# A change to a kernel

A Trainium2 kernel in raw Bass. Each change is traced through the code before it is run; then its result is given, and at the end why.

## The inputs

From the reference program:

~~~python
D_MODEL = 1024
BATCH = 1
SEQ = 256
DEPTH = 2
N_MEM = 256
D_FF = 2816
EPS = 1e-6
GLA_HEADS = 4
GLA_DK = D_MODEL // 2 // GLA_HEADS
GLA_DV = D_MODEL // GLA_HEADS
GLA_GATE_RANK = 16
GLA_GATE_TAU = 16.0
GLA_CHUNK = 64
MLA_HEADS = 8
MLA_Q_RANK = 384
MLA_KV_RANK = 256
MLA_NOPE = 128
MLA_ROPE = 64
MLA_DV = 128
ROPE_BASE = 10000.0
Q_BLOCK = 128
MEM_HEADS = 4
MEM_DH = 128
MEM_Q_WIDTH = MEM_HEADS * MEM_DH
MIX_WIDTH = D_MODEL + MEM_Q_WIDTH
GLA_WIDTHS = (GLA_HEADS * GLA_DK, GLA_HEADS * GLA_DK, GLA_HEADS * GLA_DV,
              GLA_GATE_RANK, GLA_HEADS * GLA_DV, MEM_Q_WIDTH)
GLA_IN = sum(GLA_WIDTHS)
GLA_SPLITS = tuple(int(c) for c in np.cumsum(GLA_WIDTHS)[:-1])
MLA_WIDTHS = (MLA_Q_RANK, MLA_KV_RANK, MLA_ROPE, MEM_Q_WIDTH)
MLA_IN = sum(MLA_WIDTHS)
MLA_SPLITS = tuple(int(c) for c in np.cumsum(MLA_WIDTHS)[:-1])
N_GLA = (DEPTH + 1) // 2
N_MLA = DEPTH // 2
RET_HEADS = 4
RET_QK_DIM = 128
RET_V_DIM = 256
MLSTM_HEADS = 4
MLSTM_QK_DIM = 128
def setup_inputs(seed=0):
    out = dict(first_inputs(seed))
    for name, value in second_inputs(seed + 1).items():
        if name != "x":
            out[name + "_2"] = value
    return out
def setup_inputs(seed=0):
    import zlib
    import numpy as np
    out = dict(_drawn_inputs(seed))
    spreads = {}
    factors = {'ffn1_norm': 3.849,
     'ffn2_norm': 5.106,
     'mix_norm': 2.693,
     'mem_norm': 8.0,
     'memq_norm': 8.0,
     'memk_norm': 8.0,
     'gla_b_alpha': 2.801,
     'gla_out_norm': 5.767,
     'mla_q_norm': 8.0,
     'mla_kv_norm': 8.0,
     'mla_qn_norm': 8.0,
     'mla_qr_norm': 8.0,
     'mla_kn_norm': 8.0,
     'mla_kr_norm': 8.0,
     'b_merge_2': 8.0,
     'conv_b_2': 8.0,
     'ret_norm_g_2': 26.29,
     'mlstm_norm_g_2': 190.991}
    for name, (base, spread) in spreads.items():
        noise = np.random.default_rng([zlib.crc32(name.encode()), seed]).standard_normal(out[name].shape)
        drawn = base * np.exp(spread * noise) if base else spread * noise
        out[name] = __import__('jax').numpy.asarray(drawn.astype(out[name].dtype))
    for name, factor in factors.items():
        out[name] = (out[name] * factor).astype(out[name].dtype)
    return out
~~~

## The kernel

This version passes the check below. Parts that the changes do not touch are left out, as marked.

~~~python
from contextlib import ExitStack
import numpy as np
import concourse.bass as bass
from concourse import mybir
F32 = mybir.dt.float32
F32R = mybir.dt.float32r
BF16 = mybir.dt.bfloat16
U32 = mybir.dt.uint32
ACT = mybir.ActivationFunctionType
ALU = mybir.AluOpType
AX_X = mybir.AxisListType.X
P = 128
# ... lines 13 to 65 left out
for _group in ((("ones", 128), ("ident", 128)),
               (("ones_half", 128), ("rope_swap", 128), ("chunk_scan", 1024), ("gla_mask", 256), ("causal", 384), ("cos_m", 256),
# ... lines 68 to 77 left out
def steps(*names):
    at = {name: i + 1 for i, name in enumerate(names)}
    return lambda name, n=0: n * len(names) + at[name]
def build(nc, d_slots, d_x, d_mem, d_params, d_params2, d_consts, d_lngb, d_out):
    with ExitStack() as ctx:
# ... lines 83 to 91 left out
        in_hi = sb("in_hi", [P, 12, T], F32R)
        in_lo = sb("in_lo", [P, 12, T], F32R)
# ... lines 94 to 98 left out
        ws = sb("ws", [P, 9 * 2048])
# ... lines 100 to 104 left out
        ps = ctx.enter_context(nc.psum_tensor("ps", [P, 8, 512], F32))
        def const(name):
            o, w = CONSTS[name]
            return consts[:, o:o + w]
# ... lines 109 to 131 left out
        def bcast(ap, n):
            return ap.unsqueeze(1).to_broadcast([ap.shape[0], n, ap.shape[1]])
        def flat(v):
            return v.rearrange("p a b -> p (a b)")
        ones, ones_half, ident = const("ones"), const("ones_half"), const("ident")
# ... lines 137 to 141 left out
        consts_set = sem("consts_set")
        evicted = sem("evicted")
# ... lines 144 to 157 left out
        rms_sq, rms_act, rms_pe, rms_dve = sem("rms_sq"), sem("rms_act"), sem("rms_pe"), sem("rms_dve")
        split_hi, split_lo = sem("split_hi"), sem("split_lo")
        gla_act, gla_dve, gla_pe, gla_turn = sem("gla_act"), sem("gla_dve"), sem("gla_pe"), sem("gla_turn")
        gla_stats, gla_ms, gla_log, gla_rstd = sem("gla_stats"), sem("gla_ms"), sem("gla_log"), sem("gla_rstd")
        att_act, att_dve, att_pe = ([sem(f"att_{e}{n}") for n in range(7)] for e in ("act", "dve", "pe"))
        att_masked, mla_sq = sem("att_masked"), sem("mla_sq")
        tok_sums, tok_log, tok_factor, tok_turned, tok_kept = (
            sem("tok_sums"), sem("tok_log"), sem("tok_factor"), sem("tok_turned"), sem("tok_kept"))
        mla_act, mla_dve, mla_pe, mla_turn = sem("mla_act"), sem("mla_dve"), sem("mla_pe"), sem("mla_turn")
# ... lines 167 to 185 left out
        def act_hi(act, c, r=0):
            j = c % RING
            act.wait_ge(raw_full[j], 16 * (c // RING + 1) + 16 * r)
            if c >= RING or not isinstance(r, int):
                act.wait_ge(slot_used, c - 2 + 3 * r)
            act.activation(whi[:, j], raw[:, j], ACT.Copy).then_inc(hi_ready, 1)
# ... lines 192 to 200 left out
        def pe_narrow(pe, j, k, at):
            w = whi[:, j, k * 256:k * 256 + P]
            pe.matmul(ps[:, 7, 0:T], w, in_hi[:, at], start=(k == 0), stop=False, skip_group_check=True)
            return pe.matmul(ps[:, 7, 0:T], w, in_lo[:, at], start=False, stop=(k == DT - 1), skip_group_check=True)
# ... lines 205 to 228 left out
        def pe_pair(pe, out, j, at=range(DT)):
            for m in range(2):
                for k in range(DT):
                    last = pe_weight(pe, out[:, m * T:(m + 1) * T], j, k * 256 + m * P, in_hi[:, at[k]], in_lo[:, at[k]],
                                     k == 0, k == DT - 1)
            return last
        def pe_pair_first(pe, out, j, at, ready):
            for k in range(DT):
                ready(k)
                for m in range(2):
                    last = pe_weight(pe, out[:, m * T:(m + 1) * T], j, k * 256 + m * P, in_hi[:, at[k]], in_lo[:, at[k]],
                                     k == 0 and m == 0, False)
            return last
        def pe_pairs_first(pe, outs, js, ready_hi, ready_lo):
            blocks = [(out[:, m * T:(m + 1) * T], j, m * P) for out, j in zip(outs, js) for m in range(2)]
            for k in range(DT):
# ... lines 245 to 251 left out
                for b, (out, j, o) in enumerate(blocks):
                    w = slice(k * 256 + o, k * 256 + o + P)
                    last = pe.matmul(out, whi[:, j, w], in_lo[:, k], start=False, stop=False, skip_group_check=True)
                    if k == DT - 1 and b % 2:
                        last.then_inc(slot_used, 1)
        def pe_wide_half(pe, out, j, g, t, at):
            a = slice(t * P, (t + 1) * P)
            for kk in range(4):
# ... lines 260 to 262 left out
                last = pe.matmul(out, in_lo[:, at[k], a], whi[:, j, w], start=False, stop=(k == DT - 1))
            return last
        def pe_wide(pe, outs, j, g, free=None, at=range(DT)):
            for t in range(2):
                if g == 0:
                    pe.wait_ge(evicted, free + t)
# ... lines 269 to 286 left out
        def dve_split(dve, n, src, hi, lo):
            dve.wait_ge(split_hi, n + 1)
            dve.tensor_tensor(lo, src, hi.bitcast(F32), ALU.subtract).then_inc(split_lo, 1)
        RA = steps("log", "factor")
        def act_rms_square(act, src, squares):
            act.activation(squares, src, ACT.Square).then_inc(rms_sq, 1)
        def act_rms_factor(act, n, sums, factor, dim, exact=False):
            act.wait_ge(rms_pe, n + 1)
            act.activation(factor, sums, ACT.Ln, scale=1.0 / dim, bias=eps[:, 0:1]).then_inc(rms_act, 1)
# ... lines 296 to 298 left out
            act.activation(factor, factor, ACT.Exp, scale=-0.5).then_inc(rms_act, 1)
# ... lines 300 to 310 left out
        def pool_squares(pool, n, ready, src, sq, step, done):
            first = n * (SQUARE_STEPS - 1)
            for i in range(4):
# ... lines 314 to 317 left out
                if i:
                    pool.wait_ge(step, first + 2 * i)
                    pool.tensor_tensor(sq[:, 0:2], sq[:, 0:2], v, ALU.add).then_inc(done if i == 3 else step, 1)
# ... lines 321 to 330 left out
        last_hi, last_lo = in_hi[:, 8:10], in_lo[:, 8:10]
# ... lines 332 to 415 left out
        def dve_tok_lo(dve, m, t):
            for h in range(2):
# ... lines 418 to 420 left out
                dve.tensor_tensor(in_lo[:, k, a], src, in_hi[:, k, a].bitcast(F32), ALU.subtract).then_inc(tok_lo, 1)
        def pe_tok_half(pe, out, w_hi, w_lo, t, pause=None, then=None):
            a, o = slice(t * P, (t + 1) * P), out[:, t * 256:(t + 1) * 256]
            for g in range(2):
# ... lines 425 to 430 left out
                for k in range(4 * g, 4 * g + 4):
                    w = slice(k * 256, k * 256 + 256)
                    last = pe.matmul(o, in_lo[:, k, a], w_hi[:, w], start=False, stop=(k == DT - 1), skip_group_check=True)
            return last
        def pe_first_pair(pe, outs, m, c, half):
            for t in range(2):
                a, o = slice(t * P, (t + 1) * P), outs[t]
                for g in range(2):
# ... lines 439 to 449 left out
                    for kk in range(4):
                        k, w = 4 * g + kk, slice(kk * 512, kk * 512 + 512)
                        last = pe.matmul(o, in_lo[:, k, a], w_hi[:, w], start=False, stop=(k == DT - 1), skip_group_check=True)
# ... lines 453 to 542 left out
        def dve_ffn_in(dve, f, gain, k):
            dve.wait_ge(fin_hi, DT * f + k + 1)
            dve.scalar_tensor_tensor(in_lo[:, k], x[:, k], par(gain, k), in_hi[:, k].bitcast(F32), ALU.mult, ALU.subtract)\
# ... lines 546 to 548 left out
        def act_first_squares(act):
            for i in range(4):
                act.activation(sq_ffn[:, 2 * i:2 * i + 2], x[:, 2 * i:2 * i + 2], ACT.Square).then_inc(first_sq, 1)
        def dve_first_sum(dve):
            dve.wait_ge(first_sq, 1)
            for i in range(1, 4):
# ... lines 555 to 557 left out
                dve.tensor_tensor(sq_ffn[:, 0:2], sq_ffn[:, 0:2], sq_ffn[:, 2 * i:2 * i + 2], ALU.add)\
# ... lines 559 to 675 left out
            if f in (3, 4):
                dve_first_lo(dve, FFN_END[f], 0)
            elif f < 3:
                dve_lo(dve, c + FFN_SLOTS, r3)
                dve_lo(dve, c + FFN_SLOTS + 1, r3)
        def dve_add(dve, i, slots, scale, then=None):
            for k in range(DT):
                if k == 6:
                    dve.wait_ge(slot_used, slots)
                elif k % 2 == 0:
                    dve.wait_ge(acc_bank, 3 * i + k // 2 + 1)
                dve.scalar_tensor_tensor(x[:, k], acc[:, k], scale, x[:, k], ALU.mult, ALU.add).then_inc(x_done, 1)
                if then is not None and k:
# ... lines 689 to 695 stand in the diff
        att_small = sb("att_small", [P, 7, 4, 8])
        def att_rows(n):
            return [att_small[:, n, i, 0:2 * ATT_HEADS[n]].rearrange("p (t h) -> p t h", t=2) for i in range(4)]
        def att_keys(n, t):
            return P if n in ATT_MLA and t == 0 else 2 * P
        def att_view(n, v):
            return v[:, 0:ATT_HEADS[n] * (384 if n in ATT_MLA else 512)].rearrange("p (h k) -> p h k", h=ATT_HEADS[n])
        def att_ps(n, b):
            return ps[:, b:b + ATT_HEADS[n], 0:384 if n in ATT_MLA else 512]
        def att_tile(n, v, t):
            return v[:, :, 0:256] if t else v[:, :, 256:256 + att_keys(n, 0)]
        def pe_scores(pe, n, b, products):
            for h in range(ATT_HEADS[n]):
                for t in range(2):
                    pairs = products(h, t)
                    for i, (q, k) in enumerate(pairs):
                        last = pe.matmul(att_tile(n, att_ps(n, b), t)[:, h], q, k[:, 0:att_keys(n, t)], start=(i == 0),
                                         stop=(i == len(pairs) - 1), skip_group_check=True)
# ... lines 714 to 722 stand in the diff
            last.then_inc(att_pe[n], 1)
        def pe_attend(pe, n, b, probs_t, value):
            out, src = banks(b, ATT_HEADS[n] // 2, ATT_HEADS[n], T), att_view(n, probs_t)
            pe.wait_ge(att_act[n], AA("copied"))
            for h in range(ATT_HEADS[n]):
                pe.matmul(out[:, h], value(h, 0), src[:, h, 0:T], start=True, stop=False, skip_group_check=True)
                o = out[:, h, P:T] if n in ATT_MLA else out[:, h]
                last = pe.matmul(o, value(h, 1), src[:, h, T:], start=False, stop=True, skip_group_check=True)
            last.then_inc(att_pe[n], 1)
        def dve_att_max(dve, n, b, probs):
            row_max, neg_max, _, _ = att_rows(n)
            src = att_ps(n, b)
            dve.wait_ge(att_pe[n], AP_("scores"))
            if n in ATT_MLA:
                dve.tensor_tensor(att_view(n, probs), src, bcast(const("causal"), ATT_HEADS[n]), ALU.add).then_inc(att_masked, 1)
                src = att_view(n, probs)
                dve.wait_ge(att_masked, ATT_MLA.index(n) + 1)
            for t in range(2):
                last = dve.tensor_reduce(row_max[:, t], att_tile(n, src, t), AX_X, ALU.max)
            last.then_inc(att_dve[n], 1)
            dve.wait_ge(att_dve[n], AD("max"))
            dve.tensor_scalar(neg_max, row_max, -ATT_SCALE[n], None, ALU.mult).then_inc(att_dve[n], 1)
        def act_att_exp(act, n, b, probs):
            _, neg_max, row_sum, _ = att_rows(n)
            out = att_view(n, probs)
            src = out if n in ATT_MLA else att_ps(n, b)
            act.wait_ge(att_dve[n], AD("neg"))
            for h in range(ATT_HEADS[n]):
                for t in range(2):
                    last = act.activation(att_tile(n, out, t)[:, h], att_tile(n, src, t)[:, h], ACT.Exp, scale=ATT_SCALE[n],
                                          bias=neg_max[:, t, h:h + 1], accum_out=row_sum[:, t, h:h + 1])
            last.then_inc(att_act[n], 1)
        def dve_att_scale(dve, n, probs):
            _, _, row_sum, row_rec = att_rows(n)
            dve.wait_ge(att_act[n], AA("exp"))
            dve.reciprocal(row_rec, row_sum).then_inc(att_dve[n], 1)
# ... lines 759 to 766 stand in the diff
        def act_att_parts(act, n, b, k0, at, m):
            act.wait_ge(att_pe[n], AP_("out"))
            act_split(act, banks(b, ATT_HEADS[n] // 2, ATT_HEADS[n], T)[:, k0:k0 + m], in_hi[:, at:at + m])
        def dve_att_parts(dve, n, sp, b, k0, at, m):
            dve_split(dve, sp, banks(b, ATT_HEADS[n] // 2, ATT_HEADS[n], T)[:, k0:k0 + m], in_hi[:, at:at + m], in_lo[:, at:at + m])
        def pe_out_part(pe, c, i, at, kk, ms):
            j = (c + i) % RING
            if kk == 0:
                pe.wait_ge(lo_ready, c + i + 1)
            a_hi, a_lo = in_hi[:, at[2 * i + kk]], in_lo[:, at[2 * i + kk]]
            for m in ms:
                last = pe_weight(pe, acc[:, m], j, kk * D + m * P, a_hi, a_lo, i == 0 and kk == 0 and m % 2 == 0, False)
            return last
        def pe_out_last(pe, c, at):
            i = WOUT_SLOTS - 1
            pe.wait_ge(lo_ready, c + i + 1)
            pe_acc_last(pe, (c + i) % RING, lambda kk: in_hi[:, at[2 * i + kk]], lambda kk: in_lo[:, at[2 * i + kk]])
        def pe_out(pe, c, i, at):
            pe.wait_ge(lo_ready, c + i + 1)
            pe_acc_slot(pe, (c + i) % RING, lambda kk: in_hi[:, at[2 * i + kk]], lambda kk: in_lo[:, at[2 * i + kk]])\
# ... lines 787 to 793 left out
        def dve_head_norm(dve, n, src, gain, factor):
            dve.wait_ge(rms_act, RA("factor", n))
            dve.scalar_tensor_tensor(src, src, par(gain), factor, ALU.mult, ALU.mult).then_inc(rms_dve, 1)
        mem, mem_y, mem_sq = view(6144, DT, T), view(8192, DT, T), view(14336, DT, T)
        mem_hi, mem_lo = in_hi[:, 0:DT], in_lo[:, 0:DT]
# ... lines 799 to 830 left out
        def pe_mem(pe, c, n, e):
            pe.wait_ge(mem_lo_ready, n + 1)
            for s in range(4):
                pe.wait_ge(lo_ready, c + s + 1)
                if s < 2:
                    if e + s >= 3:
                        pe.wait_ge(evicted, e + s - 2)
# ... lines 838 to 842 left out
        def act_mem(act, c, n, e):
            def evict(s):
# ... lines 845 to 849 left out
                if s < 2:
                    act.activation(flat(mem_k[:, 2 * s:2 * s + 2]), src, ACT.Copy).then_inc(evicted, 1)
                else:
                    act.activation(mem_v[:, s - 2], src, ACT.Copy).then_inc(evicted, 1)
            act_log_exp(act)
            for i in range(4):
                act.wait_ge(x_done, DT * 3 * n + 2 * i + 2)
                act.activation(sq_main[:, 2 * i:2 * i + 2], x[:, 2 * i:2 * i + 2], ACT.Square).then_inc(mix_sq, 1)
# ... lines 858 to 861 left out
            act.wait_ge(rms_dve, RMS_MIX[n] + 1)
# ... lines 863 to 871 left out
            act.wait_ge(evicted, e + 4)
            act_rms_square(act, flat(mem_k), memk_sq)
            act_log(act)
        def pool_mix_squares(pool, n):
            pool.wait_ge(mix_sq, 4 * n + 1)
            for i in range(1, 4):
# ... lines 878 to 880 left out
                pool.tensor_tensor(sq_main[:, 0:2], sq_main[:, 0:2], sq_main[:, 2 * i:2 * i + 2], ALU.add)\
                    .then_inc(mix_step if i < 3 else rms_sq, 1)
        def dve_mem(dve, c, n):
            dve_lo(dve, c + 2)
            dve_lo(dve, c + 3)
            dve.wait_ge(rms_act, RA("factor", RMS_MIX[n]))
            for k in range(DT):
                last = dve.scalar_tensor_tensor(y_main[:, k], x[:, k], par(f"mix_norm{n}", k), stat[:, :], ALU.mult, ALU.mult)
            last.then_inc(rms_dve, 1)
            dve_split(dve, SPLIT_MIX[n], y_main[:, 0:4], in_hi[:, 8:12], in_lo[:, 8:12])
# ... lines 891 to 895 left out
            dve_split(dve, SPLIT_MIX[n] + 1, y_main[:, 4:6], in_hi[:, 0:2], in_lo[:, 0:2])
            dve_split(dve, SPLIT_MIX[n] + 2, y_main[:, 6:8], in_hi[:, 2:4], in_lo[:, 2:4])
        def pe_mix_tile(pe, n, k):
            if k in (0, 4, 6):
                pe.wait_ge(split_lo, SPLIT_MIX[n] + {0: 1, 4: 2, 6: 3}[k])
        RMS_MIX, RMS_MEMK, RMS_MEMQ, RMS_KV, RMS_CQ = (0, 3), (1, 4), (2, 5), 6, 7
        RMS_CHUNK = 8
        SPLIT_MIX, SPLIT_MEMO = (0, 8), (6, 13)
        SPLIT_GLA, SPLIT_LAT = 3, 11
        SPLIT_B2, SPLITS2 = 19, 10
        E_MEM, E_IN, E_B2 = (0, 18), (4, 22), 27
        W_MEM, W_GLA, W_B2, W_LAYER2 = (0, 5), 1, 6, 8
        assert E_IN[0] + 14 == E_MEM[1] and E_IN[1] + MLA_IN_SLOTS == E_B2
        GA = steps("low", "abs", "exp", "log", "en", "e", "e_last", "e_b", "decay")
        GD = steps("z", "min", "scan", "d_ref", "qe", "ke", "d_last", "k1", "qi", "k2", "k3a", "k3b",
                   "k2b", "masked", "scores", "gated0", "gated1")
        GP = steps("z", "scores", "out")
# ... lines 913 to 929 left out
        w_alpha = const("w_alpha")
        def chunks(v):
            return v.rearrange("p (g c) -> p g c", c=GLA_C)
        def last_of(v, i):
            return chunks(v)[:, :, i:i + 1].to_broadcast([P, 16, GLA_C])
# ... lines 935 to 941 left out
        def pe_gla(pe):
            c = L0_IN
            def run(a, b):
                for s in range(a, b):
                    pe.wait_ge(lo_ready, c + s + 1)
                    pe.wait_ge(evicted, E_IN[0] + s - 3)
# ... lines 948 to 989 left out
            pe.wait_ge(gla_dve, GD("scores"))
            pe.wait_ge(evicted, E_IN[0] + S_R - 1)
# ... lines 992 to 1012 left out
            pe.wait_ge(evicted, E_MEM[1])
            pe.wait_ge(rms_dve, RMS_MEMQ[0] + 1)
            pe_scores(pe, 0, 4, lambda h, t: [(g_qm[:, h, t * P:(t + 1) * P], mem_k[:, h])])
            turn_out(1)
            pe.wait_ge(split_lo, SPLIT_GLA + 1)
            out(0, (0, 1, 4, 5))
            out(1, (0, 1, 4, 5))
            pe.wait_ge(split_lo, SPLIT_GLA + 3)
# ... lines 1021 to 1026 left out
            pe.wait_ge(split_lo, SPLIT_MEMO[0] + 1)
            pe_out(pe, L0_OUT, 4, GLA_OUT_AT)
            pe.wait_ge(split_lo, SPLIT_MEMO[0] + 2)
            pe_out_last(pe, L0_OUT, GLA_OUT_AT)
        def act_gla(act):
# ... lines 1032 to 1034 left out
            def copy(s, out, func=ACT.Copy):
# ... lines 1036 to 1038 left out
                act.activation(out, src if len(out.shape) == 2 else pair(src), func).then_inc(evicted, 1)
            def wide(s, q, t, out, func=ACT.Copy):
# ... lines 1041 to 1044 left out
                act.activation(out[:, t, 512 * (q % 2):512 * (q % 2) + 512], ps[:, 4 + (E_IN[0] + s + t - 1) % 3, :], func)\
                    .then_inc(evicted, 1)
# ... lines 1047 to 1057 left out
            act.wait_ge(gla_act, GA("exp"))
# ... lines 1059 to 1068 left out
            act.wait_ge(evicted, E_IN[0] + S_V - 1)
# ... lines 1070 to 1086 left out
            act.wait_ge(rms_dve, RMS_MEMQ[0] + 1)
# ... lines 1088 to 1115 left out
        def dve_gla(dve):
# ... lines 1117 to 1123 left out
            for h in range(HEADS):
                last = dve.tensor_scalar(g_z[:, h * T:(h + 1) * T], z_ps[:, h], par("b_alpha", h), None, ALU.add)
# ... lines 1126 to 1130 left out
            dve.tensor_tensor_scan(g_b, const("chunk_scan"), g_z, 0.0, ALU.mult, ALU.add).then_inc(gla_dve, 1)
# ... lines 1132 to 1136 left out
            dve.wait_ge(evicted, E_IN[0] + S_QM - 1)
# ... lines 1138 to 1168 left out
            dve.wait_ge(gla_pe, GP("scores"))
            dve.wait_ge(gla_dve, GD("k2b"))
            for h in range(HEADS):
                last = dve.copy_predicated(g_sc[:, h, 0:256], const("gla_mask").bitcast(U32), ps[:, h, 0:256])
# ... lines 1173 to 1194 left out
            dve.tensor_tensor(g_ms[:, :], g_ms[:, :], g_mv[:, :, 1], ALU.add).then_inc(gla_ms, 1)
            lo(13)
            def gated(t, pair_):
                dve.wait_ge(evicted, E_IN[0] + S_R + 2 * pair_ + t)
# ... lines 1199 to 1203 left out
            def out_lo(g):
                dve.wait_ge(split_hi, SPLIT_GLA + 1 + 2 * g)
                for d in range(2):
                    last = dve.scalar_tensor_tensor(gla_places(in_lo, g, d), gla_turned(g, d), par("gla_out", d),
                                                    gla_places(in_hi, g, d).bitcast(F32), ALU.mult, ALU.subtract)
                last.then_inc(split_lo, 1 + g)
# ... lines 1210 to 1227 left out
        MA = steps("v0", "v1")
        MP = steps("k0", "v0")
        MD = steps("kr_s", "kr_c", "kr_turned", "copy0", "copy1", "copy2", "copy3", "qr_s", "copy4", "qr_c", "qr_turned")
        MT = steps("kr", "qr")
        m_in = view(0, 10, T)
        m_qm, m_lat, m_kr = view(0, 4, T), view(1024, 6, T), view(1536, T)
        m_qn, m_qr, m_kn, m_v = view(2560, 8, T), view(4608, 4, T), view(5632, 8, T), view(7680, 2, 1024)
        m_lat_sq, m_lat_factor = view(9728, 6, T), view(11776, 3, T)
        m_qm_sq, m_qm_factor = view(13824, 1024), view(14848, 1024)
        m_sq, m_factor = [view(9728, 1024), view(10752, 1024)], [view(11776, 1024), view(12800, 1024)]
# ... lines 1238 to 1242 left out
        def pair_bank(n):
            return (0, 2, 6, 4, 6, 4)[n - 1]
        def pair_probs(n):
            if n < 3:
                return mem_probs[n - 1]
            return m_probs[(n - 1) % 2], m_probs_t[(n - 1) % 2]
        KV, KR, CQ = (0, 2, "mla_kv", 256), (2, 1, "kr", 64), (3, 3, "mla_q", 384)
        KV_AT, CQ_AT = (4, 5), (6, 7, 8)
        kv_sums, kr_sums, cq_sums = (ps[:, 7, 0:T], ps[:, 7, T:2 * T], ps[:, 6, 0:T])
        CHUNKS = [(flat(m_kn[:, 0:4]), "kn", 128), (flat(m_kn[:, 4:8]), "kn", 128), (flat(m_qr), "qr", 64),
                  (flat(m_qn[:, 0:4]), "qn", 128), (flat(m_qn[:, 4:8]), "qn", 128)]
        TOK = (0, 1, 3, 4)
        m_tok = view(14848, 1024), view(12800, 1024)
        tok_ms, tok_r = sb("tok_ms", [P, 4, 8]), sb("tok_r", [P, 4, 8])
        MLA_OUT_AT = (10, 11, 0, 1, 2, 3, 4, 5, 6, 7, 8, 9)
        memq_sums = banks(2, 2, 1024)
        def chunk_ps(i):
            return banks(4 + 2 * (i % 2), 2, 1024)
        def chunk_sums(i):
            return banks(2 * (i % 2), 2, 1024)
        def wait_chunk(engine, i):
            if i in (0, 5):
                engine.wait_ge(mla_pe, MP("v0" if i else "k0"))
            else:
                engine.wait_ge(slot_used, L1_UP + (None, 1, 2, 3, 4, None, 5)[i])
        def pe_mla(pe):
            c = L1_IN
            def run(a, b):
                for s in range(a, b):
                    pe.wait_ge(lo_ready, c + s + 1)
                    pe.wait_ge(evicted, E_IN[1] + s - 2)
                    pe_pair(pe, ps[:, 4 + (E_IN[1] + s) % 3, :], (c + s) % RING, MIX_AT).then_inc(slot_used, 1)
            pe.wait_ge(lo_ready, c + 1)
            pe.wait_ge(evicted, E_IN[1] - 2)
# ... lines 1277 to 1279 left out
            pe_head_norm(pe, RMS_MEMQ[1], m_qm_sq, memq_sums)
# ... lines 1281 to 1288 left out
            def chunk(i):
                out = chunk_ps(i)
                u = (0, 0, 1, 2, 3, 4, 4)[i]
                pe.wait_ge(lo_ready, c + u + 1)
                if i >= 2:
                    pe.wait_ge(mla_dve, MD(f"copy{i - 2}"))
                j = (c + u) % RING
                if i in TOK:
                    places = KV_AT if i < 2 else CQ_AT
                    for t in range(2):
                        o, a = out[:, t * 512:(t + 1) * 512], slice(t * P, (t + 1) * P)
                        for k, at in enumerate(places):
                            first = k * 1024 + 512 * i if i < 2 else k * 512
                            w = slice(first, first + 512)
                            pe.matmul(o, in_hi[:, at, a], whi[:, j, w], start=(k == 0), stop=False)
                            pe.matmul(o, in_hi[:, at, a], wlo[:, j, w], start=False, stop=False)
                            last = pe.matmul(o, in_lo[:, at, a], whi[:, j, w], start=False, stop=(k == len(places) - 1))
                elif i < 5:
                    for m in range(4):
                        for k, at in enumerate(CQ_AT):
                            last = pe_weight(pe, out[:, m * T:(m + 1) * T], j, (m * 3 + k) * P, in_hi[:, at], in_lo[:, at],
                                             k == 0, k == len(CQ_AT) - 1)
                else:
                    a = slice((i - 5) * P, (i - 4) * P)
                    for half in range(2):
                        o = out[:, half * 512:half * 512 + 512]
                        for k, at in enumerate(KV_AT):
                            w = slice(k * 1024 + half * 512, k * 1024 + half * 512 + 512)
                            pe.matmul(o, in_hi[:, at, a], whi[:, j, w], start=(k == 0), stop=False)
                            pe.matmul(o, in_hi[:, at, a], wlo[:, j, w], start=False, stop=False)
                            last = pe.matmul(o, in_lo[:, at, a], whi[:, j, w], start=False, stop=(k == 1))
                last.then_inc(mla_pe if i in (0, 5) else slot_used, 1)
            def sums(i):
                pe_head_norm(pe, RMS_CHUNK, m_sq[i % 2], chunk_sums(i), ones_half, (mla_sq, i + 1))
# ... lines 1323 to 1329 left out
            def scores(n):
                if n >= 3:
                    pe.wait_ge(split_lo, SPLIT_MEMO[1] + n - 2)
# ... lines 1333 to 1348 left out
                    return m_v[:, m, h * P:(h + 1) * P]
                pe_attend(pe, n, pair_bank(n), pair_probs(n)[1], value)
            def out(i, kk, ms=range(DT)):
                if kk == 0:
                    pe.wait_ge(split_lo, SPLIT_MEMO[1] + i + 1)
                return pe_out_part(pe, L1_OUT, i, MLA_OUT_AT, kk, ms)
            pe.wait_ge(rms_dve, RMS_MEMK[1] + 1)
            pe.wait_ge(rms_dve, RMS_MEMQ[1] + 1)
            scores(1)
            scores(2)
            pe.wait_ge(rms_sq, RMS_KV + 1)
            latent_sums(kv_sums, KV)
            latent_sums(kr_sums, KR).then_inc(rms_pe, 1)
            c = L1_IN
# ... lines 1363 to 1375 stand in the diff
            pe.wait_ge(rms_act, RA("log", RMS_CQ))
            chunk(1)
            attend(2)
            pe.wait_ge(split_lo, SPLIT_LAT + 2)
            chunk(2)
            pe.wait_ge(split_lo, SPLIT_MEMO[1] + 1)
            turn_chunk(0)
            chunk(3)
            pe.wait_ge(split_lo, SPLIT_MEMO[1] + 2)
            turn_chunk(1)
            pe.wait_ge(tok_kept, 1)
            sums(2)
            chunk(4)
            pe.wait_ge(tok_kept, 2)
            turn_chunk(3)
            pe.wait_ge(rms_act, RA("log", RMS_CHUNK))
            pe.wait_ge(rms_dve, RMS_CHUNK + 1)
            for i in range(2):
                last = pe.matmul(ps[:, i, :], const("rope_swap"), flat(m_qr)[:, 512 * i:512 * i + 512], start=True, stop=True)
            last.then_inc(mla_turn, 1)
            chunk(5)
            pe.wait_ge(mla_dve, MD("qr_s"))
            turn_chunk(4)
            chunk(6)
# ... lines 1400 to 1402 left out
            scores(3)
# ... lines 1404 to 1407 left out
            for n in range(3, 7):
                turn(n)
                if n < 6:
                    scores(n + 1)
# ... lines 1412 to 1414 left out
            pe.wait_ge(split_lo, SPLIT_MEMO[1] + 6)
            pe_out_last(pe, L1_OUT, MLA_OUT_AT)
        def act_mla(act):
            c = L1_IN
            def copy(s):
                act.wait_ge(slot_used, c + s + 1)
                act.activation(flat(m_in[:, 2 * s:2 * s + 2]), ps[:, 4 + (E_IN[1] + s) % 3, :], ACT.Copy).then_inc(evicted, 1)
            c = L1_UP
            def factor(i):
                q = TOK.index(i)
                act.wait_ge(tok_sums, q + 1)
                act.activation(tok_r[:, q], tok_ms[:, q], ACT.Ln, scale=1.0 / 128, bias=eps[:, 0:1]).then_inc(tok_log, 1)
                act.wait_ge(tok_log, q + 1)
                act.activation(tok_r[:, q], tok_r[:, q], ACT.Exp, scale=-0.5).then_inc(tok_factor, 1)
            def keep(i):
                act.wait_ge(tok_turned, TOK.index(i) + 1)
                act.activation(CHUNKS[i][0], chunk_sums(i), ACT.Copy, scale=par(CHUNKS[i][1])).then_inc(tok_kept, 1)
            def value(t):
                wait_chunk(act, 5 + t)
                act.activation(m_v[:, t], chunk_ps(5 + t), ACT.Copy).then_inc(mla_act, 1)
            def square(i):
                if i in TOK:
                    wait_chunk(act, i)
                    src = chunk_ps(i)
                else:
                    act.wait_ge(mla_dve, MD(f"copy{i}"))
                    src = CHUNKS[i][0]
                act.activation(m_sq[i % 2], src, ACT.Square).then_inc(mla_sq, 1)
            def exp(n):
                act_att_exp(act, n, pair_bank(n), pair_probs(n)[0])
            def turned(n):
                act_att_turned(act, n, pair_bank(n), pair_probs(n)[1])
            def parts(n):
                act_att_parts(act, n, pair_bank(n), 0, PAIR_AT[n - 1], 2)
            def latent_factor(n, groups):
                act.wait_ge(rms_pe, n + 1)
                for i, out, group in groups:
                    last = act.activation(m_lat_factor[:, i], out, ACT.Ln, scale=1.0 / group[3], bias=eps[:, 0:1])
                last.then_inc(rms_act, 1)
                act.wait_ge(rms_act, RA("log", n))
                i, m = groups[0][0], len(groups)
                act.activation(m_lat_factor[:, i:i + m], m_lat_factor[:, i:i + m], ACT.Exp, scale=-0.5).then_inc(rms_act, 1)
            c = L1_IN
            act_hi(act, c + 2)
            copy(0)
# ... lines 1460 to 1462 left out
            act.wait_ge(evicted, E_IN[1] + 2)
            act_rms_square(act, flat(m_qm), m_qm_sq)
# ... lines 1465 to 1467 left out
            act_hi(act, c + 5)
            copy(3)
            act.wait_ge(evicted, E_IN[1] + 4)
            act.wait_ge(rms_dve, RMS_MEMK[1] + 1)
            act_rms_square(act, m_lat[:, 0:3], m_lat_sq[:, 0:3])
            act_hi(act, c + 6)
            exp(1)
            latent_factor(RMS_KV, ((0, kv_sums, KV), (1, kr_sums, KR)))
            exp(2)
            act.wait_ge(rms_dve, RMS_KV + 1)
            act_split(act, m_lat[:, 0:2], in_hi[:, 4:6])
            copy(4)
            act.wait_ge(evicted, E_B2)
# ... lines 1481 to 1492 stand in the diff
            parts(2)
            factor(1)
            act_hi(act, c + 3)
            keep(0)
            square(2)
            act_hi(act, c + 4)
            square(3)
            keep(1)
            factor(3)
            act_rms_factor(act, RMS_CHUNK, chunk_sums(2), m_factor[0], CHUNKS[2][2])
            act_hi(act, c + 5)
            square(4)
            keep(3)
            factor(4)
# ... lines 1507 to 1510 left out
            exp(3)
            act_hi(act, L1_OUT + 2)
            for n in range(3, 7):
                turned(n)
                if n < 6:
                    exp(n + 1)
                parts(n)
                act_hi(act, L1_OUT + n)
            act_hi(act, L1_OUT + 7)
        def dve_mla(dve):
            c = L1_IN
            c = L1_UP
            def copy(i):
                wait_chunk(dve, i)
                dve.tensor_copy(CHUNKS[i][0], chunk_ps(i)).then_inc(mla_dve, 1)
            def norm(i):
                dve_head_norm(dve, RMS_CHUNK, CHUNKS[i][0], CHUNKS[i][1], m_factor[i % 2])
            def reduce(i):
                dve.wait_ge(mla_sq, i + 1)
                dve.tensor_reduce(tok_ms[:, TOK.index(i)], m_sq[i % 2].rearrange("p (g f) -> p g f", f=P), AX_X, ALU.add)\
                    .then_inc(tok_sums, 1)
            def scale_tok(i):
                q = TOK.index(i)
                dve.wait_ge(tok_factor, q + 1)
                if i > 2:
                    dve.wait_ge(tok_turned, 5 - i)
                dve.tensor_tensor(m_tok[i % 2].rearrange("p (g f) -> p g f", f=P),
                                  chunk_ps(i).rearrange("p (g f) -> p g f", f=P),
                                  tok_r[:, q].unsqueeze(2).to_broadcast([P, 8, P]), ALU.mult).then_inc(mla_dve, 1)
            def att_max(n):
                dve_att_max(dve, n, pair_bank(n), pair_probs(n)[0])
            def scale(n):
                dve_att_scale(dve, n, pair_probs(n)[0])
            def parts(n):
                dve_att_parts(dve, n, SPLIT_MEMO[1] + n - 1, pair_bank(n), 0, PAIR_AT[n - 1], 2)
            def latents(n, groups):
                dve.wait_ge(rms_act, RA("factor", n))
                for i, (k0, m, gain, _) in groups:
                    for k in range(m):
                        last = dve.scalar_tensor_tensor(m_lat[:, k0 + k], m_lat[:, k0 + k], par(gain, k), m_lat_factor[:, i],
                                                        ALU.mult, ALU.mult)
                last.then_inc(rms_dve, 1)
            c = L1_IN
            dve_lo(dve, c + 2)
            dve_head_norm(dve, RMS_MEMK[1], flat(mem_k), "memk1", memk_factor)
            dve_lo(dve, c + 3)
            dve_lo(dve, c + 4)
            dve_head_norm(dve, RMS_MEMQ[1], flat(m_qm), "memq1", m_qm_factor)
            dve_lo(dve, c + 5)
            att_max(1)
            att_max(2)
            dve_lo(dve, c + 6)
            latents(RMS_KV, ((0, KV), (1, KR)))
            scale(1)
            dve_split(dve, SPLIT_LAT, m_lat[:, 0:2], in_hi[:, 4:6], in_lo[:, 4:6])
# ... lines 1566 to 1573 stand in the diff
                r = slice(64 * i, 64 * i + 64)
                last = dve.tensor_tensor(m_kr2[r, i], m_kr[r], m_kr_t[r], ALU.add)
# ... lines 1576 to 1582 stand in the diff
            scale_tok(1)
            parts(2)
            copy(2)
            dve_lo(dve, c + 3)
            dve_lo(dve, c + 4)
            reduce(3)
            scale_tok(3)
            norm(2)
            reduce(4)
            dve.wait_ge(mla_turn, MT("qr"))
            dve.tensor_tensor(m_qr_t, banks(0, 2, 4, T), bcast(const("sin_m"), 4), ALU.mult).then_inc(mla_dve, 1)
            scale_tok(4)
            dve.tensor_tensor(m_qr, m_qr, bcast(const("cos_m"), 4), ALU.mult).then_inc(mla_dve, 1)
            dve.wait_ge(mla_dve, MD("qr_c"))
            dve.tensor_tensor(m_qr, m_qr, m_qr_t, ALU.add).then_inc(mla_dve, 1)
# ... lines 1598 to 1620 left out
        ones_row = ones[0:4, 0:1].to_broadcast([4, T])
# ... lines 1622 to 1695 left out
        def dve_head_lo(dve, n, sp, gain, k0, m, at):
            dve.wait_ge(split_hi, sp + 1)
            for k in range(k0, k0 + m):
                last = dve.scalar_tensor_tensor(in_lo[:, at + k - k0], head_turned(n, k), gain(k),
                                                in_hi[:, at + k - k0].bitcast(F32), ALU.mult, ALU.subtract)
            last.then_inc(split_lo, 1)
# ... lines 1702 to 1708 left out
        def dve_ln_add(dve, l, i, v, new, t, part):
            dve.scalar_tensor_tensor(v, v, DEEP_ALPHA, new, ALU.mult, ALU.add).then_inc(ln_sum, 1)
# ... lines 1711 to 1718 left out
        def dve_ln_tok(dve, l, which, t, stats, parts):
# ... lines 1720 to 1729 left out
            for h in range(2):
                v = x_tok[:, t, h]
                dve.wait_ge(ln_centred, 2 * q + h + 1)
                dve.scalar_tensor_tensor(v, v, ln_r[:, t:t + 1], b[:, h], ALU.mult, ALU.add).then_inc(y_done, 1)
        TD = steps(*(f"{s}{p}" for p in range(4) for s in ("cos", "sin", "turned")), "scores", "gated")
        TP = steps("scores", "out")
        r_q, r_k = r_qk[:, 0:4], r_qk[:, 4:8]
        r_o = view(12288, 2, 1024)
        LA = steps("i", "f", "i_low", "f_low", "abs", "exp", "log", "en", "aT", "conv0", "conv1", "conv2", "conv3", "decays")
        LD = steps("i_sum", "f_sum", "logf", "b", "a", "m", "nm", *(f"conv{g}_{d}" for g in range(4) for d in range(4)), "x", "scores",
                   "neg_den", "denom", "recip", "gated")
        LP_ = steps("aT", "scores", "out")
# ... lines 1742 to 1745 left out
        XD = steps("ret0", "ret1", "ret2", "ret3", *(f"{s}{i}" for i in range(4) for s in ("ml", "mix")))
# ... lines 1747 to 1750 left out
        def bank2(s):
            return ps[:, 4 + (E_B2 + pair2(s)) % 3, :]
        def dve_entry(dve, t, h):
# ... lines 1754 to 1756 left out
            dve.scalar_tensor_tensor(v, ps[:, 2 * t + h, :], 0.5, v, ALU.mult, ALU.add).then_inc(y_done, 1)
# ... lines 1758 to 1760 left out
        def layer2_pe(pe, l):
# ... lines 1762 to 1764 left out
            def run(a, b):
                for s in range(a, b):
                    pe.wait_ge(lo_ready, B2 + s + 1 + 3 * r3)
                    pe.wait_ge(evicted, E_B2 + pair2(s) - 2 + er)
                    pe_pair(pe, bank2(s), (B2 + s) % RING).then_inc(slot_used, 1)
            def wide(a, g):
                pe.wait_ge(lo_ready, B2 + a + g + 1 + 3 * r3)
                pe_wide(pe, (bank2(a), bank2(a + 1)), (B2 + a + g) % RING, g, E_B2 + pair2(a) - 2 + er)
            n = 2 * l
            pe.wait_ge(evicted, E_B2 + er - 1)
# ... lines 1775 to 1785 left out
            pe.wait_ge(ret_dve, TD("scores", l))
            pe.wait_ge(evicted, E_B2 + pair2(S_MQK) + er)
# ... lines 1788 to 1807 left out
            pe.wait_ge(ml_dve, LD("scores", l))
# ... lines 1809 to 1828 left out
            def parts(at):
                def ready(k):
                    if k in at:
                        pe.wait_ge(split_lo, sp + at[k])
                return ready
            for i in proj(B2_RET, 0, RET_AT, parts({0: 1, 4: 2, 6: 3})):
                if i == 0:
                    pe.wait_ge(evicted, E_B2 + PAIRS2 + er)
# ... lines 1837 to 1844 left out
            for k in range(DT):
                ready(k)
                w = slice(k * 256, k * 256 + 256)
                for t in range(2):
# ... lines 1849 to 1852 left out
                    last = pe.matmul(o, in_lo[:, k, a], whi[:, c % RING, w], start=False, stop=False, skip_group_check=True)
# ... lines 1854 to 1866 left out
        def layer2_act(act, l):
# ... lines 1868 to 1877 left out
            def copy(s, out, func=ACT.Copy):
# ... lines 1879 to 1881 left out
                act.activation(out, src, func).then_inc(evicted, 1)
            def copy_turned(s):
# ... lines 1884 to 1888 left out
                act.activation(r_swap[64:128, p], pair(bank2(s))[0:64], ACT.Copy).then_inc(evicted, 1)
            def merge_gate(s, out, i):
# ... lines 1891 to 1894 left out
                last.then_inc(evicted, 1)
# ... lines 1896 to 1900 left out
            def wide(s, q, t, out, func=ACT.Copy):
# ... lines 1902 to 1905 left out
                act.activation(out[:, t, 512 * (q % 2):512 * (q % 2) + 512], bank2(s + t), func).then_inc(evicted, 1)
# ... lines 1907 to 1928 left out
            act.wait_ge(ml_act, LA("exp", l))
# ... lines 1930 to 2019 left out
        def layer2_dve(dve, l):
# ... lines 2021 to 2026 left out
            def turn(p):
                v, w = r_qk[:, 2 * p:2 * p + 2], r_swap[:, 2 * p:2 * p + 2]
                dve.wait_ge(evicted, E_B2 + pair2(S_RQK) + p + 1 + er)
                dve.tensor_tensor(v, v, bcast(const("cos_r"), 2), ALU.mult).then_inc(ret_dve, 1)
                dve.tensor_tensor(w, w, bcast(const("sin_r"), 2), ALU.mult).then_inc(ret_dve, 1)
                dve.wait_ge(ret_dve, TD(f"sin{p}", l))
                dve.tensor_tensor(v, v, w, ALU.add).then_inc(ret_dve, 1)
            def conv(g):
                dve.wait_ge(evicted, E_B2 + pair2(S_MQK) + g + 1 + er)
                for d in range(4):
                    if d:
                        dve.wait_ge(ml_dve, LD(f"conv{g}_{d - 1}", l))
                    for m in (2 * g, 2 * g + 1):
# ... lines 2040 to 2042 left out
                        else:
                            last = dve.scalar_tensor_tensor(l_c[:, m, d:T], l_qk[:, m, 0:T - d], w, l_c[:, m, d:T],
                                                            ALU.mult, ALU.add)
# ... lines 2046 to 2070 left out
            dve.tensor_tensor(rows[0:4, ROW_I], rows[0:4, ROW_I], rows[0:4, ROW_B], ALU.add).then_inc(ml_dve, 1)
            dve.tensor_tensor(rows[0:4, ROW_F], rows[0:4, ROW_F], rows[0:4, ROW_M], ALU.add).then_inc(ml_dve, 1)
# ... lines 2073 to 2076 left out
            dve.tensor_tensor_scan(rows[0:4, ROW_B], ones_row, rows[0:4, ROW_F], 0.0,
                                   ALU.mult, ALU.add).then_inc(ml_dve, 1)
# ... lines 2079 to 2088 left out
            dve.wait_ge(ret_pe, TP("scores", l))
            dve.tensor_tensor(scores2, ps[:, 0:4, 0:384], const("ret_decay").rearrange("p (h c) -> p h c", h=HEADS), ALU.mult)\
# ... lines 2091 to 2108 left out
            mask = const("ml_mask")
# ... lines 2110 to 2119 left out
            dve.wait_ge(ml_pe, LP_("scores", l))
            dve.scalar_tensor_tensor(scores2, ps[:, 0:4, 0:384], 128 ** -0.5, scores2, ALU.mult, ALU.mult).then_inc(ml_dve, 1)
            lo(21)
            dve.wait_ge(evicted, E_B2 + pair2(S_MO) + er)
# ... lines 2124 to 2134 left out
            dve.wait_ge(ml_dve, LD("recip", l))
# ... lines 2136 to 2141 left out
            dve.wait_ge(evicted, E_B2 + pair2(S_GA) + er)
# ... lines 2143 to 2150 left out
            def ret_out(i):
                v = gate_a[:, 2 * i:2 * i + 2]
                dve.wait_ge(slot_used, B2_RET + i + 1 + 3 * r3)
                dve.wait_ge(evicted, E_B2 + pair2(S_GB) + er)
                dve.tensor_tensor(v, v, pair(ps[:, i, :]), ALU.mult).then_inc(mix_dve, 1)
            def mix(i):
                v, w = gate_a[:, 2 * i:2 * i + 2], gate_b[:, 2 * i:2 * i + 2]
                dve.wait_ge(slot_used, B2_ML + i + 1 + 3 * r3)
                dve.wait_ge(evicted, E_B2 + PAIRS2 + er)
                dve.tensor_tensor(w, w, pair(ps[:, 4 + i, :]), ALU.mult).then_inc(mix_dve, 1)
                dve.wait_ge(mix_dve, XD(f"ml{i}", l))
                dve.tensor_tensor(v, v, w, ALU.add).then_inc(mix_dve, 1)
            def mix_lo(i):
                k = slice(2 * i, 2 * i + 2)
                dve_split(dve, sp + 6 + i, gate_a[:, k], in_hi[:, k], in_lo[:, k])
            OUT_ORDER = ((0, 0), (0, 1), (1, 0), (1, 1), (2, 0), (3, 0), (2, 1), (3, 1))
            def out(i, t):
# ... lines 2168 to 2172 left out
                dve_ln_add(dve, l, OUT_ORDER.index((i, t)) + 1, v, ps[:, out_bank(i, t), t * 256:(t + 1) * 256], t, i)
# ... lines 2174 to 2222 left out
        def layer2_pool(pool, l):
# ... lines 2224 to 2227 left out
            pool.dma_start(m_all, m_dram[l].rearrange("h t -> (h t)").unsqueeze(0).to_broadcast([P, HEADS * T])
# ... lines 2229 to 2231 left out
            pool.wait_ge(split_lo, sp + 10)
# ... lines 2233 to 2399 left out
def _constants():
# ... lines 2401 to 2410 left out
    before = (i[:, None] <= i[None]).astype(f)
# ... lines 2412 to 2415 left out
    put("rope_swap", (i[:, None] == (i[None] ^ 32)).astype(f))
# ... lines 2417 to 2419 left out
    for h in range(4):
        inside = np.exp(gamma[h] * np.maximum(rel, 0)).astype(f) * before
        dec.append(np.concatenate([inside, inside, np.exp(gamma[h] * (rel + 128)).astype(f)], axis=1))
# ... lines 2423 to 2483 left out
        for name, src in (("ffn1_norm", "ffn1_norm"), ("ffn2_norm", "ffn2_norm"), ("mix_norm", "mix_norm"),
                          ("mem_norm", "mem_norm"), ("memq", "memq_norm"), ("memk", "memk_norm")):
# ... lines 2486 to 2511 left out
~~~

## The check

Each version is built for the chip and then run in the instruction-level simulator with its race detector on. The run must end, and the outputs must be finite and agree with the reference within bounds. A version can fail by a data race, a semaphore race, a deadlock, NaN or inf, wrong values, a read of memory that it has not written, or a refusal by the build. The simulator fills memory that was never written with NaN and refuses most reads of bytes that still belong to an earlier tile.

## Change 1, to the kernel above

~~~diff
--- before.py
+++ after.py
@@ -689,7 +689,7 @@
                     then(k - 1)
             if then is not None:
                 then(DT - 1)
-        AP_, AD, AA = steps("scores", "turned", "out"), steps("max", "neg", "recip", "probs"), steps("exp", "copied")
+        AP_, AD, AA = steps("scores", "turned", "out"), steps("max", "neg", "recip", "probs0", "probs1"), steps("exp", "copied")
         ATT_MLA = (3, 4, 5, 6)
         ATT_SCALE = (128 ** -0.5,) * 3 + ((128 + 64) ** -0.5,) * 4
         ATT_HEADS = (HEADS, 2, 2, 2, 2, 2, 2)
@@ -714,9 +714,9 @@
             last.then_inc(att_pe[n], 1)
         def pe_turn(pe, n, b, probs):
             out, src = att_ps(n, b), att_view(n, probs)
-            pe.wait_ge(att_dve[n], AD("probs"))
-            for h in range(ATT_HEADS[n]):
-                for t in range(2):
+            for t in range(2):
+                pe.wait_ge(att_dve[n], AD(f"probs{t}"))
+                for h in range(ATT_HEADS[n]):
                     for m in range(att_keys(n, t) // P):
                         o = m * 256 + (t - (n in ATT_MLA and m)) * P
                         last = pe.transpose(out[:, h, o:o + P], att_tile(n, src, t)[:, h, m * P:(m + 1) * P], ident)
@@ -759,8 +759,8 @@
             dve.wait_ge(att_dve[n], AD("recip"))
             for t in range(2):
                 v = att_tile(n, att_view(n, probs), t)
-                last = dve.tensor_tensor(v, v, row_rec[:, t].unsqueeze(2).to_broadcast([P, ATT_HEADS[n], att_keys(n, t)]), ALU.mult)
-            last.then_inc(att_dve[n], 1)
+                dve.tensor_tensor(v, v, row_rec[:, t].unsqueeze(2).to_broadcast([P, ATT_HEADS[n], att_keys(n, t)]), ALU.mult)\
+                    .then_inc(att_dve[n], 1)
         def act_att_turned(act, n, b, probs_t):
             act.wait_ge(att_pe[n], AP_("turned"))
             act.activation(att_view(n, probs_t), att_ps(n, b), ACT.Copy).then_inc(att_act[n], 1)
@@ -1363,13 +1363,13 @@
             run(4, 5)
             c = L1_UP
             turn(1)
+            pe.wait_ge(rms_dve, RMS_KV + 1)
+            pe.matmul(kv_sums, const("rope_swap"), m_kr, start=True, stop=True).then_inc(mla_turn, 1)
+            pe.wait_ge(split_lo, SPLIT_LAT + 1)
+            chunk(0)
+            pe.wait_ge(evicted, E_B2)
             pe.wait_ge(rms_sq, RMS_CQ + 1)
             latent_sums(cq_sums, CQ).then_inc(rms_pe, 1)
-            pe.wait_ge(rms_dve, RMS_KV + 1)
-            pe.matmul(kv_sums, const("rope_swap"), m_kr, start=True, stop=True).then_inc(mla_turn, 1)
-            pe.wait_ge(evicted, E_B2)
-            pe.wait_ge(split_lo, SPLIT_LAT + 1)
-            chunk(0)
             attend(1)
             turn(2)
             pe.wait_ge(mla_dve, MD("kr_s"))
@@ -1481,12 +1481,12 @@
             act_rms_square(act, m_lat[:, 3:6], m_lat_sq[:, 3:6])
             c = L1_UP
             turned(1)
+            act_hi(act, c + 2)
+            square(0)
             latent_factor(RMS_CQ, ((2, cq_sums, CQ),))
+            factor(0)
             act.wait_ge(rms_dve, RMS_CQ + 1)
             act_split(act, m_lat[:, 3:6], in_hi[:, 6:9])
-            act_hi(act, c + 2)
-            square(0)
-            factor(0)
             turned(2)
             parts(1)
             square(1)
@@ -1566,8 +1566,6 @@
             scale(2)
             dve.wait_ge(mla_turn, MT("kr"))
             dve.tensor_tensor(m_kr_t, kv_sums, const("sin_m"), ALU.mult).then_inc(mla_dve, 1)
-            latents(RMS_CQ, ((2, CQ),))
-            dve_split(dve, SPLIT_LAT + 1, m_lat[:, 3:6], in_hi[:, 6:9], in_lo[:, 6:9])
             dve.tensor_tensor(m_kr, m_kr, const("cos_m"), ALU.mult).then_inc(mla_dve, 1)
             dve.wait_ge(mla_dve, MD("kr_c"))
             for i in range(2):
@@ -1576,7 +1574,9 @@
             last.then_inc(mla_dve, 1)
             c = L1_UP
             reduce(0)
+            latents(RMS_CQ, ((2, CQ),))
             scale_tok(0)
+            dve_split(dve, SPLIT_LAT + 1, m_lat[:, 3:6], in_hi[:, 6:9], in_lo[:, 6:9])
             dve_lo(dve, c + 2)
             reduce(1)
             parts(1)
~~~

### Trace

1. Hunks in order.
   - `AD` grows to five steps: max 1, neg 2, recip 3, probs0 4, probs1 5.
   - `pe_turn` puts t outside, waiting on `att_dve[n]` at 4, then 5.
   - `dve_att_scale` increments once per t.
   - `pe_mla` moves the rope_swap matmul (bank 7) and `chunk(0)` (banks 4, 5) ahead of `evicted` E_B2 and the CQ sums (bank 6).
   - `act_mla` moves `act_hi(c + 2)` and `square(0)` ahead of `latent_factor(RMS_CQ, ...)`, and `factor(0)` ahead of the CQ split.
   - `dve_mla` moves CQ `latents` after `reduce(0)` and the CQ split after `scale_tok(0)`.

2. Can the t-split let a transpose read unscaled probabilities? t=0 uses columns 256:384 (or 256:512), t=1 uses 0:256, which are disjoint. Increment 4 sits on the t=0 multiply and 5 on the t=1 multiply, both completion increments on the Vector engine's FIFO. For MLA the outputs are o=0 at (t0,m0), 128 at (t1,m0), 256 at (t1,m1): the same set as before. The old scores in PSUM are dead, because `dve.wait_ge(att_act[n], AA("exp"))` precedes the scaling. This hunk holds.

3. `chunk(0)` loses the E_B2=27 wait in front of it. Which copies used its banks 4 and 5? Bank is 4+(22+s)%3: s=2 gives 4, s=3 gives 5, s=4 gives 6. Copies 2 and 3 make `evicted` 26. ACT runs `act.wait_ge(evicted, E_IN[1] + 4)` before `act_split(act, m_lat[:, 0:2], in_hi[:, 4:6])`. DVE's split waits on that, and PE's `pe.wait_ge(split_lo, SPLIT_LAT + 1)` waits on DVE. Banks 4 and 5 are free by that chain.

4. Bank 6: the CQ sums still follow `pe.wait_ge(evicted, E_B2)`, so copy(4) has finished reading it. In bank 7, the rope matmul overwrites `kv_sums` after `rms_dve` RMS_KV+1, which follows the factor that ACT derived from it. Both are ordered.

5. Is there a cycle? PE: turn(1), swap, chunk(0), CQ sums. ACT: turned(1), `act_hi(c + 2)` (needs slot_used L1_UP, reached after run(4,5)), square(0) (needs `mla_pe` 1 from chunk(0)), CQ factor (needs `rms_pe`), factor(0) (needs reduce(0)), then rms_dve CQ. DVE: scale(2), the kr work, reduce(0) (needs square(0)), latents CQ (needs the CQ factor), scale_tok(0) (needs factor(0)), split (needs the ACT split). Each wait points to an instruction reached earlier, so no cycle shows.

6. What does the moved `square(0)` write? `act.activation(m_sq[i % 2], src, ACT.Square)` with i=0 writes `m_sq[0]` = `view(9728, 1024)`, words 9728 to 10751. `m_lat_sq` = `view(9728, 6, T)` with T=256 spans 9728 to 11263. Its rows 3:6, filled by `act_rms_square(act, m_lat[:, 3:6], m_lat_sq[:, 3:6])`, occupy 10496 to 11263. Row 3, 10496 to 10751, lies inside `m_sq[0]`. The units are words: `m_lat` at 1024 with six rows ends at 2560, where `m_qn` starts.

7. Who reads row 3? `latent_sums(cq_sums, CQ)`, with CQ=(3, 3, "mla_q", 384). Its body is left out, but `RMS_CQ` is signalled by the square into `m_lat_sq[:, 3:6]`, and k0=3, m=3 select exactly those rows. Before the change, `latent_factor` came ahead of square(0), and its `act.wait_ge(rms_pe, n + 1)` held the overwrite until PE had read the squares.

8. Does another wait now take that role? square(0) waits through `wait_chunk(act, 0)` for `mla_pe` 1, incremented by chunk(0)'s last matmul. PE issues the CQ sums after chunk(0). PE's waits in between are `evicted` 27 and `rms_sq` RMS_CQ+1, both met by ACT before `turned(1)`; neither concerns square(0). So ACT's write to 10496:10752 and PE's read of it run unordered, both released by chunk(0)'s completion.

9. If the write lands first, row 3 holds squares of the KV up-projection and the query latent factor is wrong. In the other rows of `m_sq[0]`, KV and KR squares were already consumed before `rms_pe` for RMS_KV. `m_sq[1]` begins at 10752 (rows 4 and 5); square(1) stays after the CQ factor, so only row 3 is exposed.

10. Forecast: the attention split and bank reuse hold. The lost `rms_pe` wait in front of square(0) leaves a write and a read of the same SBUF words unordered on every schedule. The race detector should report it before the resulting wrong values are compared.

Verdict before the run: it fails with a data race (chance of passing: 4 in 100).

### Result

The version failed with a data race.

~~~text
RaceCondition: Single-core race (core 0)
WRITE(ws) without proper synchronization with prior op READ(ws) which is PE instruction #6217, but this WRITE is only synchronized with PE instructions through #6216.
Prior Instruction I-6995 :  PE Matmult wait:S[rms_sq]>=8 out=[dt.float32@ps_set+3072:[[4096, 128], [1, 256]]] in=[dt.float32@ws_set+10496:[[18432, 128], [1, 256]], dt.float32@consts_set:[[3200, 128], [1, 128]]] start_tensor_calc=True stop_tensor_calc=False tile_size=(128, 128) tile_position=(0, 0) 
Current Instruction I-842 : ACT Activation wait:S[mla_pe]>=1 out=[dt.float32@ws_set+9728:[[18432, 128], [1, 1024]]] in=[dt.float32@ps_set+2048:[[4096, 128], [1, 1024]], 0, 1, 0] func=ActivationFunctionType.Square  update:S[mla_sq]++1
~~~

## Trying a fix

Steps 6 to 8 found this: I-842 is `square(0)` writing from word 9728, released by `mla_pe` 1; I-6995, PE #6217, reads row 3 at 10496. Swapping the two ACT calls restores the `rms_pe` wait and keeps `chunk(0)` early.

~~~diff
--- before.py
+++ after.py
@@ -1483,6 +1483,6 @@
             turned(1)
             act_hi(act, c + 2)
+            latent_factor(RMS_CQ, ((2, cq_sums, CQ),))
             square(0)
-            latent_factor(RMS_CQ, ((2, cq_sums, CQ),))
             factor(0)
             act.wait_ge(rms_dve, RMS_CQ + 1)
~~~

`latent_factor` waits for `rms_pe` at `RMS_CQ + 1`, counted on the last CQ sums matmul, so `square(0)` now follows every read of row 3. No count changes. PE reaches those sums without needing `square(0)`, and DVE's `reduce(0)` still precedes CQ `latents`, so no cycle appears. Banks 4 and 5 stay protected through `split_lo`. The remaining risk is a second hazard in left-out lines that the first report hid. Chance of passing: 90 in 100.

The patched version passed the check.

The pass confirms that ACT waits for the CQ sums before `square(0)` writes; the patched version was not run on a chip. This cures the fault: `chunk(0)` and `act_hi(act, c + 2)` stay early. It gives up placing `square(0)` ahead of the CQ factor. Putting the CQ sums and their two waits back ahead of `chunk(0)` on PE would also order the pair, but lose the early chunk. No hunk was tested alone.

## Why change 1 failed

The rule comes from the message: a write must be synchronised with the earlier read of its bytes. Before the change, `act.wait_ge(rms_pe, n + 1)` inside `latent_factor` held ACT until PE had read the squares. PE's own order held it too: the CQ sums stood ahead of `chunk(0)`, whose last matmul raises the `mla_pe` that `square(0)` waits for. The change took away both, by moving `square(0)` on ACT and `chunk(0)` on PE.

The Trainium skill's overview page calls unsynchronised concurrent access to the same memory a real hazard. On a chip the CQ sums could take in squares of the wrong tensor; not run.

The trace in hindsight. The forecast before the first run was right: the run failed with the data race that it named. Step 6 decided it with the overlap, and steps 7 and 8 found the reader and the lost wait. Step 7 rested on the left-out body of `latent_sums`; the message's read at 10496 settles where it starts. The last words of step 8 are inexact: `square(0)` waits for the completion of `chunk(0)`, but the CQ sums only stand behind it in PE's order and wait for no count from it. The pair is unordered all the same. The attention split of step 2 and the bank 4 and 5 chain of step 3 stand unchanged in the patched version, which passed.

To carry over. When an activation is moved ahead of a factor step on the same engine, list the waits inside that step and compare the word range of the moved output with every scratch view that those waits kept alive.
